# A change to a kernel

A Trainium2 kernel in Tile. Each change is traced through the code before it is run; then its result is given, and at the end why.

## The inputs

From the reference program:

~~~python
D_MODEL = 1024
BATCH = 1
SEQ = 1024
DEPTH = 1
DEC_BATCH = 8
DEC_SEQ = 8
PAST_LEN = 8192
PAGE_SIZE = 128
SGU_WIDTH = D_MODEL
SGU_GROUPS = 4
SGU_CHUNK = 128
MLSTM_WIDTH = D_MODEL
MLSTM_HEADS = 4
MLSTM_DK = MLSTM_WIDTH // MLSTM_HEADS
MLSTM_DV = MLSTM_WIDTH // MLSTM_HEADS
MLSTM_CHUNK = 128
POOL_WIDTH = D_MODEL
POOL_WINDOWS = (2, 4, 8, 16)
POOL_GROUPS = 4
POOL_BUF = 15
N_BRANCH = 3
EPS = 1e-6
IN_SIZES = (N_BRANCH * D_MODEL, SGU_WIDTH, SGU_WIDTH, SGU_WIDTH,
            MLSTM_WIDTH, MLSTM_WIDTH, MLSTM_WIDTH, MLSTM_WIDTH, MLSTM_WIDTH,
            MLSTM_HEADS, MLSTM_HEADS, POOL_WIDTH, POOL_WIDTH)
N_IN = sum(IN_SIZES)
kernel_name = "gated_sgu_mlstm_pool_decoder_step"
_first_inputs = setup_inputs
_narrow_inputs = setup_inputs
~~~

The reference program's inputs, by name, type and shape:

~~~text
x_prompt: float32 [1, 1024, 1024]
x_sample: float32 [8, 8, 1024]
c_prompt: float32 [1, 1024]
c_sample: float32 [8, 1024]
state_mlstm_C: float32 [1, 8, 4, 256, 256]
state_mlstm_n: float32 [1, 8, 4, 256]
state_mlstm_m: float32 [1, 8, 4]
state_pool: float32 [1, 8, 15, 1024]
w_mod: float32 [1, 1024, 3072]
b_mod: float32 [1, 3072]
norm_g: float32 [1, 1024]
w_in: float32 [1, 1024, 13320]
b_if: float32 [1, 8]
sgu_ln_g: float32 [1, 1024]
sgu_ln_b: float32 [1, 1024]
w_sgu: float32 [1, 4, 128, 128]
b_sgu: float32 [1, 4, 128]
mlstm_norm_g: float32 [1, 1024]
w_pool: float32 [1, 4, 256, 256]
pool_scale: float32 [1, 1024]
w_br_a: float32 [1, 1024, 1024]
w_br_b: float32 [1, 1024, 1024]
w_br_c: float32 [1, 1024, 1024]
w_out: float32 [1, 1024, 1024]
final_norm_g: float32 [1024]
~~~

## The kernel

This version passes the check below. Parts that the changes do not touch are left out, as marked.

~~~python
import numpy as np
import concourse.bacc as bacc
import concourse.bass as bass
import concourse.tile as tile
from concourse import mybir
from concourse.bass_utils import run_bass_kernel_spmd
F32 = mybir.dt.float32
F32R = mybir.dt.float32r
AF = mybir.ActivationFunctionType
ALU = mybir.AluOpType
PSUM = bass.MemoryType.PSUM
DRAM = bass.MemoryType.DRAM
D = 1024
TP = 1024
NB = 8
TS = 64
T = TP + TS
NH = 4
KT = 8
EPS = 1e-6
NEG = -1e30
GROUPS = ((0, 364), (364, 362), (726, 362))
# ... lines 23 to 27 left out
PW = 264
HT = 272
MG7 = 5
PACE = 1.5
class Stream:
# ... lines 33 to 41 left out
        self.live = 0
        self.units = 0
# ... lines 44 to 46 left out
    def add(self, src, cols=256, seven=False):
# ... lines 48 to 55 left out
    def raw(self, name):
        self.live += 1
        return self.kb.wraw.tile([128, 528], F32, tag="raw", name=self.kb.nm(name))
    def load(self):
        if self.nload >= len(self.loads):
            return
        p, q = self.loads[self.nload]
        t = p["raw"][q] = self.raw("raw")
        if p["seven"]:
            kh, f = ((0, 0), (0, 1), (1, 1), (1, 0))[q]
            self.kb.nc.sync.dma_start(t[:, :512], p["src"][kh, f])
        else:
            c = p["cols"]
            self.kb.nc.sync.dma_start(t[:, : 2 * c].rearrange("p (k c) -> p k c", c=c), p["src"][:, q * 2 : q * 2 + 2, :])
        self.nload += 1
    def fetch(self, want):
        while self.nload < min(want, len(self.loads)):
            if self.live >= self.RAW - 1 and self.nload >= self.steps[self.nprep][2]:
                p, j, _ = self.steps[self.nprep]
# ... lines 75 to 77 left out
    def flush(self):
        if self.pending is not None:
            lo, src, hi = self.pending
            self.pending = None
            self.kb.V.tensor_tensor(out=lo, in0=src, in1=hi.bitcast(F32), op=ALU.subtract)
    def step(self):
# ... lines 84 to 89 left out
        raw = p["raw"]
        n = 512 if p["seven"] else 2 * p["cols"]
        V = kb.V
# ... lines 93 to 110 left out
        hi, lo = (kb.wsp.tile([128, 528], F32R, tag="u", name=kb.nm(x))[:, :n] for x in ("whi", "wlo"))
# ... lines 112 to 124 left out
        if self.pending is not None and any(self.pending[0] is u[1] for u in p["u"][:n]):
            self.flush()
    def part(self, p, which, k, cols):
# ... lines 128 to 130 left out
    def used(self, p):
        self.units -= len(p["u"])
class Builder:
# ... lines 134 to 138 left out
        self.V = tc.nc.vector
        self.A = tc.nc.scalar
        self.G = tc.nc.gpsimd
        self.PE = tc.nc.tensor
        self.S = tc.nc.sync
        self.side = []
# ... lines 145 to 149 left out
    def nm(self, s):
        self.uid += 1
        return f"{s}_{self.uid}"
    def slot(self, shape, dt=F32, name="s"):
        n = int(np.prod(shape[1:]))
        assert n <= SW, shape
        t = self.slots.tile([128, SW], dt, tag="s", name=self.nm(name))
        v = t[: shape[0], :n]
        if len(shape) == 3:
            v = v.rearrange("p (a b) -> p a b", b=shape[2])
        elif len(shape) == 4:
            v = v.rearrange("p (a b c) -> p a b c", b=shape[2], c=shape[3])
        return v
    def ps(self):
        return self.psum.tile([128, 512], F32, tag="ps", name=self.nm("ps"))
    def const(self, shape, name, dt=F32):
        return self.consts.tile(shape, dt, name=name)
    def cload(self, key, shape=None, src=None):
        src = self.i[key] if src is None else src
        t = self.const(list(shape or src.shape), "c_" + key)
        self.S.dma_start(t, src)
        return t
    def split(self, src, hi, lo):
        self.A.copy(hi, src)
        self.V.tensor_tensor(out=lo, in0=src, in1=hi.bitcast(F32), op=ALU.subtract)
# ... lines 175 to 179 left out
        self.G.tensor_tensor(out=y, in0=x, in1=self.mhalf[:p, :n], op=ALU.pow)
    def rsqrt_end(self, y, x, t):
        self.V.scalar_tensor_tensor(out=t, in0=y, scalar=-0.5, in1=x, op0=ALU.mult, op1=ALU.mult)
        self.V.tensor_tensor(out=t, in0=t, in1=y, op=ALU.mult)
        self.V.scalar_tensor_tensor(out=y, in0=t, scalar=1.5, in1=y, op0=ALU.add, op1=ALU.mult)
    def tick(self, n=1):
        self.advance(self.side2)
        self.owed += n
        while self.owed >= 1:
            self.owed -= 1
            self.advance(self.side)
    @staticmethod
    def advance(lane):
        while lane:
            try:
                next(lane[0])
                return
            except StopIteration:
                lane.pop(0)
    def drain(self):
        while self.side or self.side2:
            self.advance(self.side)
            self.advance(self.side2)
    def prep_some(self, panel, u, total):
        self.st.flush()
        want = -(-NQ * (u + 2) // max(1, total - 1))
        nxt = self.st.queue.index(panel) + 1
        if nxt < len(self.st.queue):
# ... lines 208 to 217 stand in the diff
            fs = slice(f * 128, f * 128 + 128)
            trip = ((0, ah), (0, al), (1, ah))
            for j, (w, a) in enumerate(trip):
                self.PE.matmul(ps[:, :n], part(panel, w, k, fs), a[:, g0 : g0 + n],
                               start=(k == 0 and j == 0), stop=(k == nk - 1 and j == 2))
        if kouter:
            pss = [self.ps() for _ in units]
            for k in range(nk):
                if hook is not None:
                    hook(k)
                for (f, g), p in zip(units, pss):
                    mms(p, f, g, k)
                self.prep_some(panel, k, nk)
            self.st.used(panel)
            for (f, g), p in zip(units, pss):
                evac(f, g, p[:, : GROUPS[g][1]])
            return
        for u, (f, g) in enumerate(units):
            p = self.ps()
            for k in range(nk):
                mms(p, f, g, k)
                if k == nk // 2 - 1:
                    self.tick(self.pace / 2)
# ... lines 241 to 246 stand in the diff
        part = self.st.part
        cs = slice(0, cols)
        for u, t in enumerate(order):
            p = self.ps()
            if t < 8:
                ts = slice(t * 128, t * 128 + 128)
                for k in range(KT):
                    ah, al = acts[k]
                    for j, (a, w) in enumerate(((ah, 0), (ah, 1), (al, 0))):
                        self.PE.matmul(p[:, :cols], a[:, ts], part(panel, w, k, cs),
                                       start=(k == 0 and j == 0), stop=(k == KT - 1 and j == 2))
                    if k == 3:
                        self.tick(self.pace / 2)
                evac(t, p[:, :cols])
            else:
                for k in range(KT):
                    for j in range(2):
                        self.PE.matmul(p[:, :cols], stack[:, k, :], part(panel, j, k, cs),
                                       start=(k == 0 and j == 0), stop=(k == KT - 1 and j == 1))
                r = self.tmp.tile([64, PW], F32, tag="smp", name=self.nm("smp"), bufs=2)
                self.A.copy(r[:, :cols], p[64:128, :cols])
# ... lines 268 to 273 left out
    def seven(self, panel, B, evac, scale=None):
        V, A, PE, st = self.V, self.A, self.PE, self.st
# ... lines 276 to 280 left out
        cut = lambda n: bank[n][:, :, :HT]
        def temp(name):
            return self.tmp.tile([128, 2 * HT], F32, tag="tt", name=self.nm(name), bufs=5).rearrange("p (g n) -> p g n", g=2)
# ... lines 284 to 333 left out
            tc.tile_pool(name="wraw", bufs=Stream.RAW) as self.wraw,
            tc.tile_pool(name="wsp", bufs=2 * Stream.UNITS) as self.wsp,
            tc.tile_pool(name="tmp", bufs=3) as self.tmp,
            tc.tile_pool(name="slots", bufs=34) as self.slots,
# ... lines 338 to 343 left out
    def body(self):
        i = self.i
        self.st = st = Stream(self)
        pan = {}
# ... lines 348 to 363 left out
        self.pan = pan
        self.qd = self.dtile([8, 128, T], "qd")
# ... lines 366 to 378 left out
        self.gated = self.dtile([9, D], "gated")
        tc = self.tc
        with tc.tile_pool(name="psumA", bufs=8, space=PSUM) as self.psum:
            self.start()
        with tc.tile_pool(name="pairs", bufs=1, space=PSUM) as self.pairs:
            self.seven_panels()
        with tc.tile_pool(name="psumB", bufs=8, space=PSUM) as self.psum:
# ... lines 386 to 388 left out
    def start(self):
        i, V, A, G, PE, S = self.i, self.V, self.A, self.G, self.PE, self.S
        smp = slice(TP, T)
        bview = lambda ap: ap.rearrange("p (b j) -> p b j", j=8)
        bcol = lambda ap: ap.unsqueeze(2).to_broadcast([128, 8, 8])
        cnt = {}
# ... lines 395 to 416 stand in the diff
        G.memset(zero, 0.0)
        def keep_warm(n=4):
            p = self.ps()
            for _ in range(n):
                PE.matmul(p[:64, :64], zero, zero, start=True, stop=True)
        keep_warm(20)
        self.mhalf = self.const([128, 16], "mhalf")
        G.memset(self.mhalf, -0.5)
        ones = self.const([128, 1], "ones")
        G.memset(ones, 1.0)
        self.scs = self.slot([128, KT, 64], F32R, name="scs")
        V.tensor_copy(self.scs, zero.unsqueeze(1).to_broadcast([128, KT, 64]))
        sc = self.const([128, KT, 9], "sc")
# ... lines 430 to 437 stand in the diff
        rs = self.const([128, 9], "rs")
# ... lines 439 to 476 stand in the diff
                if n < 4:
                    V.tensor_scalar(am[:, k, :], v, bmod[:, 1, k : k + 1], ng[:, k : k + 1], ALU.add, ALU.mult)
                else:
# ... lines 480 to 510 stand in the diff
            if part == "high" and k == 0:
                sums.append([self.ps() for _ in range(6)])
            ah, al = xsp[k]
            for u in range(6):
                f, (g0, m) = u // 3, GROUPS[u % 3]
                fs = slice(f * 128, f * 128 + 128)
                for j, (ww, a) in enumerate(((1, al),) if part == "low" else ((1, ah), (0, ah))):
                    PE.matmul(sums[-1][u][:, :m], self.st.part(w, 1 - ww, k, fs), a[:, g0 : g0 + m],
# ... lines 519 to 563 stand in the diff
                    G.dma_start(self.b12d[k, j], t[:, 2 * HT :].bitcast(F32))
        def shift_split():
            self.scs2 = self.slot([128, KT, 64], F32R, name="scs2")
            V.tensor_copy(self.scs2, zero.unsqueeze(1).to_broadcast([128, KT, 64]))
            A.copy(self.scs2[:, :, 0:9], sm)
            V.tensor_tensor(out=self.scs2[:, :, 32:41], in0=sm, in1=self.scs2[:, :, 0:9].bitcast(F32), op=ALU.subtract)
        def shift_mm():
            w = (w0, w1)[nxt("sh")]
            p = self.ps()
            for k in range(KT):
                for j in range(2):
                    PE.matmul(p[:64, :256], self.scs2[:, k, :], self.st.part(w, j, k, slice(0, 256)),
                              start=(k == 0 and j == 0), stop=(k == KT - 1 and j == 1))
# ... lines 577 to 587 stand in the diff
        def raw_rows():
# ... lines 589 to 667 stand in the diff
        t2 = [t[:, half] for t in self.t2[j // 2]]
        self.split(b1, *t2)
        self.t4[j] = b0
        lo, up = slice(0, W), slice(W, T)
        both = lambda t, s: tuple(x[:, s] for x in t)
        self.B[1][j] = both(self.h[j], lo)
        self.B[2][j] = both(self.h[j + 4], lo)
        self.B[3][j] = both(self.h[j + 4], up)
        self.B[4][j] = both(self.h[j], up)
        self.B[5][j] = both(t13, lo)
        self.B[6][j] = tuple(t2)
        self.B[7][j] = both(t13, up)
        yield
    def put_t4(self, j):
        self.split(self.t4.pop(j), *self.B[4][j])
    def seven_panels(self):
        V, A, G, S = self.V, self.A, self.G, self.S
        W = 2 * HT
        view = lambda t: t.rearrange("p (g n) -> p g n", g=2)
        for nm_, n in self.SEVEN:
            if nm_ != "za":
                rows = {}
            def row(f, t, rows=rows):
# ... lines 691 to 697 left out
            def evac(f, t, src, nm_=nm_):
                d = row(f, t)
                if nm_ == "k":
                    if (f, t) == (0, 0):
                        A.mul(d, src, 0.0625)
                    else:
                        A.copy(d, src)
                    done(self.kd, f)
                elif nm_ == "u":
                    A.activation(d, src, AF.Gelu_apprx_tanh)
                elif nm_ == "mg":
                    A.activation(d, src, AF.Tanh, scale=0.5)
                    done(self.mgd, f)
                else:
                    x = self.tmp.tile([128, W], F32, tag="tt", name=self.nm("ev"), bufs=5)
                    x = view(x) if nm_ == "za" else d
                    A.activation(x, src, AF.Tanh, scale=0.5)
# ... lines 715 to 718 left out
            self.seven(self.pan[nm_, n], self.B, evac, 0.0625 if nm_ == "k" else None)
        for j in range(4):
            for m in range(2):
                S.dma_start(self.h[j][m][:, W:].bitcast(F32), self.b12d[j, m])
        self.hs = self.slot([128, KT, 128], F32R, name="hstack")
        for k in (4, 5, 6, 7, 0, 1, 2, 3):
            hh, hl = self.h[k]
# ... lines 726 to 743 stand in the diff
        row = self.slot([9, D], name="gate")
        bm = self.slot([9, D], name="bgate")
        S.dma_start(bm, i["bmodg"].partition_broadcast(9))
        def load(n):
            if n == 4:
                return None
            w = []
            for j in range(2):
                raw = self.slot([128, 4, 256], name="wg")
                S.dma_start(raw, i["w_mod"][8 + n][:, j * 4 : j * 4 + 4, :])
                w.append([raw, None, None])
            return w
        nxt = load(0)
        yield
        for n in range(4):
            w = nxt
            for j in range(2):
                w[j][1:] = [self.slot([128, 4, 256], F32R, name="wgs") for _ in range(2)]
                self.split(*w[j])
                yield
            nxt = load(n + 1)
            yield
            p = self.ps()
            for k in range(KT):
                for j in (1, 2):
                    PE.matmul(p[:64, :256], self.scs[:, k, :], w[k // 4][j][:, k % 4, :],
                              start=(k == 0 and j == 1), stop=(k == KT - 1 and j == 2))
            r = row[:, n * 256 : n * 256 + 256]
            self.A.copy(r, p[32:41, :256])
            V.tensor_tensor(out=r, in0=r, in1=p[0:9, :256], op=ALU.add)
            V.tensor_tensor(out=r, in0=r, in1=bm[:, n * 256 : n * 256 + 256], op=ALU.add)
            yield
        V.tensor_scalar(row, row, 0.5, None, ALU.mult)
        self.G.dma_start(self.gated, row)
        self.scs = None
        yield
    def inputs_of_mixers(self):
        i, V, A, G, S = self.i, self.V, self.A, self.G, self.S
        self.w_sguT = self.slot([128, NH, 128], name="sgc")
        self.bsgu = self.slot([128, 8, 128], name="bsgu")
        S.dma_start(self.w_sguT, i["w_sguT"])
        self.w_sguS = self.cload("w_sguS")
        cm = self.slot([128, 128], name="keep")
        S.dma_start(cm, i["keep"])
        cms = self.slot([64, 64], name="keepS")
        S.dma_start(cms, i["keepS"])
        for j in range(2):
            S.dma_start(self.bsgu.rearrange("p (g j) t -> p g j t", j=2)[:, :, j, :], i["b_sgu"].partition_broadcast(128))
        self.maskp = self.cload("maskp")
        self.masks = self.cload("masks")
        self.bmask = self.cload("bmask")
        self.bif = self.cload("b_ifT")
        self.sm0 = self.cload("state_mT")
        self.n0 = self.cload("state_nT")
        self.ngc = self.cload("mnorm_gT")
        self.psc = self.cload("pool_scaleT")
        self.invc = self.const([128, NH, 16], "invc")
        S.dma_start(self.invc, i["invcnt"].partition_broadcast(128))
        for g in range(NH):
# ... lines 803 to 807 left out
        self.drain()
        self.pool_branch()
        self.pace = PACE
        self.gsb = self.const([128, 9, 8], "gsb")
        for n in range(4):
            self.a_panel(self.pan["v", n], self.h, self.hs, self.evac_tok(n, self.vd, "copy"),
                         cols=264 if n == 0 else 256)
            if n == 0:
                self.side += [self.gen_gates(), self.gen_sgu(), self.gen_gate(), self.gen_sample(), self.gen_prompt()]
        for n in range(4):
            self.a_panel(self.pan["ob", n], self.h, self.hs, self.evac_tok(n, self.od, "tanh"))
        self.hs = None
    def evac_tok(self, n, dst, kind):
        V, A = self.V, self.A
        st = {}
        def evac(t, src):
# ... lines 824 to 846 left out
    def gen_sgu(self):
        i, V, A, G, PE, S = self.i, self.V, self.A, self.G, self.PE, self.S
# ... lines 849 to 854 left out
        rs = self.const([128, 9], "ln_rs")
        rt = self.const([128, 9], "ln_rt")
        def load(t):
            m = 128 if t < 8 else 64
            a = self.slot([128, D], name="va")
            S.dma_start(a[:m], self.vad[t * 128 : t * 128 + m])
            return a
# ... lines 862 to 887 left out
        def bias(t, s, b, p):
# ... lines 889 to 899 left out
        a, nxt = load(0), load(1)
# ... lines 901 to 908 left out
        for t in range(9):
# ... lines 910 to 929 left out
            a, nxt = nxt, after
# ... lines 931 to 933 left out
    def gen_gates(self):
        i, V, A, G, PE, S = self.i, self.V, self.A, self.G, self.PE, self.S
        row = lambda nm_: self.slot([NH, T], name=nm_)
# ... lines 937 to 940 left out
        for which, dst in ((0, ir), (1, fr)):
# ... lines 942 to 950 left out
        ab = row("ab")
        V.scalar_tensor_tensor(out=ab, in0=fr, scalar=-1.0, in1=fr, op0=ALU.mult, op1=ALU.max)
        A.activation(ab, ab, AF.Exp, scale=-1.0)
        yield
        A.activation(ab, ab, AF.Ln, bias=1.0)
        V.scalar_tensor_tensor(out=fr, in0=fr, scalar=0.0, in1=ab, op0=ALU.min, op1=ALU.subtract)
# ... lines 957 to 960 left out
        V.tensor_tensor(out=ir, in0=ir, in1=b, op=ALU.subtract)
# ... lines 962 to 965 left out
        mc = self.const([NH, 17], "mc")
# ... lines 967 to 989 left out
        V.tensor_tensor(out=dec, in0=mc[:, :16], in1=me, op=ALU.subtract)
        A.activation(dec, dec, AF.Exp)
        G.dma_start(self.decd, dec)
        V.tensor_tensor(out=mns, in0=me[:, 8:16], in1=b[:, TP + 7 : T : 8], op=ALU.add)
# ... lines 994 to 1001 left out
        V.tensor_tensor(out=b, in0=b, in1=m, op=ALU.add)
        A.activation(b, b, AF.Exp, scale=-1.0)
# ... lines 1004 to 1030 left out
    def pool_branch(self):
        i, V, A, G, S = self.i, self.V, self.A, self.G, self.S
# ... lines 1033 to 1035 left out
        for g in range(4):
# ... lines 1037 to 1042 left out
            def evac_p(f, gr, ps, g=g, pbs=pbs, pss=pss):
                g0, n = GROUPS[gr]
# ... lines 1045 to 1060 left out
            def gen_pool(g=g, w=w, pbs=pbs, pss=pss, wsl=wsl):
                pooled = {}
                gates = {}
                for f in range(2):
                    pb, sb = pbs[f], pss[f]
                    cur, cs = pb, sb
                    bufs = [self.slot([128, 16 + TP], name="pa") for _ in range(2 if w > 2 else 1)]
# ... lines 1068 to 1121 left out
    def merge_gates(self):
        V, A, G, S = self.V, self.A, self.G, self.S
# ... lines 1124 to 1144 left out
        self.acts[x] = []
        self.raws = []
# ... lines 1147 to 1156 left out
        lo = self.slot([128, T], F32R, name="ylo")
        raw = lo.bitcast(F32)
# ... lines 1159 to 1172 left out
        def hook(k):
            if k > 0:
                self.prep_load(x)
                if k > 1:
                    self.prep_split(x)
        return hook
    def lstm_tail(self, c, m, t1, st6, den, h0=0, nh=NH):
        V, G = self.V, self.G
        sm = self.tmp.tile([128, 8, NH], F32, tag="lsm", name=self.nm("lsm"), bufs=2)
# ... lines 1182 to 1184 left out
        r, v, rs, rt = (sm[:m, j, :nh] for j in range(4))
        V.tensor_tensor(out=r, in0=den[:m, :nh], in1=self.cols[:m, 1, c, h0 : h0 + nh], op=ALU.max)
        V.reciprocal(r, r)
        V.tensor_tensor(out=v, in0=r, in1=r, op=ALU.mult)
        V.tensor_tensor(out=v, in0=v, in1=mv[:m, :nh, 1], op=ALU.mult)
# ... lines 1190 to 1193 left out
        V.tensor_tensor(out=rs, in0=rs, in1=r, op=ALU.mult)
# ... lines 1195 to 1198 left out
        V, G, PE = self.V, self.G, self.PE
# ... lines 1200 to 1211 left out
        rb = self.slot([128, 2, NH, m], name="rb")
# ... lines 1213 to 1215 left out
    def gen_prompt(self):
        V, A, G, PE, S = self.V, self.A, self.G, self.PE, self.S
        C = [self.slot([128, 2, 2, 258], name="C") for _ in range(2)]
# ... lines 1219 to 1256 left out
            x["ps"] = self.ps()
# ... lines 1258 to 1270 left out
            V.tensor_tensor(out=E, in0=x["ps"][:, :256].rearrange("p (h t) -> p h t", t=128), in1=E, op=ALU.mult)
# ... lines 1272 to 1323 left out
        nxt = loads(0)
# ... lines 1325 to 1370 left out
    def gen_sample(self):
        i, V, A, G, PE, S = self.i, self.V, self.A, self.G, self.PE, self.S
        m, c, t0 = TS, 8, TP
# ... lines 1374 to 1376 left out
        rb = self.weights_rows(c, m, t0, self.masks)
# ... lines 1378 to 1382 left out
        V.tensor_tensor(out=rb[:m, 0], in0=rb[:m, 0], in1=self.masks.unsqueeze(1).to_broadcast([m, NH, m]), op=ALU.add)
# ... lines 1384 to 1394 left out
        V.tensor_tensor(out=E[:, 1], in0=p[:m, : NH * m].rearrange("p (h t) -> p h t", t=m), in1=E[:, 0], op=ALU.mult)
# ... lines 1396 to 1405 left out
        for j in range(2):
# ... lines 1407 to 1409 left out
            for h in range(2):
                A.activation(kw[:, 2 * j + h, :], p[:m, h * 256 : h * 256 + 256], AF.Copy,
                             scale=self.cols[:m, 2, c, 2 * j + h : 2 * j + h + 1])
# ... lines 1413 to 1421 left out
        t1 = self.slot([64, NH, 258], name="t1")
# ... lines 1423 to 1439 left out
        def load(n):
            if n >= 16:
                return
            h, b2 = divmod(n, 4)
            Ct = pair[n] = self.slot([128, 2, 2, 258], name="C0")
            for b in range(2):
                S.dma_start(Ct[:, b, :, 0:256], i["state_C"][2 * b2 + b, h].rearrange("(d p) e -> p d e", p=128))
            G.tensor_copy(Ct[:, :, :, 256], self.n0[:, h, 2 * b2 : 2 * b2 + 2, :])
            G.memset(Ct[:, :, :, 257:258], 0.0)
# ... lines 1449 to 1468 left out
            u = self.tmp.tile([64, PW], F32, tag="smp", name=self.nm("smp"), bufs=2)
# ... lines 1470 to 1515 left out
        t1 = t2
# ... lines 1517 to 1521 left out
    def finish(self):
        i, V, A, G, S = self.i, self.V, self.A, self.G, self.S
# ... lines 1524 to 1528 left out
        for xi, x in enumerate((2, 0, 1)):
            for n in range(4):
                mg = {}
                def load(f, x=x, xi=xi, n=n, mg=mg):
                    mg[f] = self.slot([128, T], name="mgr")
                    S.dma_start(mg[f], self.mgd[x * 8 + 2 * n + f])
                    if xi == 2:
                        merged[2 * n + f] = self.slot([128, T], F32R, name="merged")
                        S.dma_start(merged[2 * n + f].bitcast(F32), self.merd[2 * n + f])
                def evac(f, g, ps, x=x, xi=xi, n=n, mg=mg, load=load):
                    g0, w = GROUPS[g]
# ... lines 1540 to 1548 left out
                    elif xi == 2:
                        lo = merged[ft]
# ... lines 1551 to 1558 left out
                acts = self.acts[x]
                if n == 2 and xi == 0:
                    self.side2.append(self.prep_y(0))
                if n == 3 and xi == 1:
                    self.drain()
# ... lines 1564 to 1575 left out
        self.acts = None
        acts = [mh[k] for k in range(KT)]
# ... lines 1578 to 1614 left out
        order = (8, 0, 1, 2, 3, 4, 5, 6, 7)
        for n in range(4):
            cs = slice(n * 256, n * 256 + 256)
            def evac(t, src, n=n, cs=cs):
# ... lines 1619 to 1624 left out
                tt = self.tmp.tile([128, 2 * HT], F32, tag="tt", name=self.nm("tt"), bufs=5)
                V.tensor_tensor(out=tt[:m, :256], in0=gt[:m, cs], in1=src, op=ALU.mult)
                V.tensor_tensor(out=x, in0=x, in1=tt[:m, :256], op=ALU.add)
                t2 = self.tmp.tile([128, 2 * HT], F32, tag="tt", name=self.nm("tt"), bufs=5)
                A.activation(t2[:m, :256], x, AF.Square, accum_out=ssq[:m, t, n : n + 1])
                if n == 3:
                    if t != order[0] and not last:
                        final(order[order.index(t) - 1], 1)
                    final(t, 0)
                G.tensor_tensor(out=x, in0=x, in1=fg[:m, cs], op=ALU.mult)
            self.a_panel(self.pan["out", n], acts, mstack, evac, order=order if n == 3 else range(9))
        final(order[-1], 1)
# ... lines 1637 to 1639 left out
_n = 0
for _name, _c0, _cnt in _BLOCKS:
    _PANEL[_name] = _n
    _n += _cnt
Builder.PANEL = _PANEL
Builder.SEVEN = tuple((b, n) for b in ("k", "zb", "zc") for n in range(4)) + tuple(
# ... lines 1646 to 1656 stand in the diff
    f = np.float32
    L = {}
    tok = np.concatenate([a["x_prompt"][0], a["x_sample"].reshape(TS, D)], 0)
    L["x_tok"] = tok
    L["xT"] = tok.T.reshape(8, 128, T)
    c = np.concatenate([a["c_prompt"], a["c_sample"]], 0)
    L["cT"] = c.T.reshape(8, 128, 9).transpose(1, 0, 2)
    wm = a["w_mod"][0]
    sel = np.zeros((64, 9), f)
    sel[np.arange(9), np.arange(9)] = 1.0
    sel[32 + np.arange(9), np.arange(9)] = 1.0
    L["sel"] = sel
    def panels(w):
        n = w.shape[1] // 256
        return w.reshape(8, 128, n, 256).transpose(2, 1, 0, 3)
    L["w_mod"] = panels(wm)
    bm = a["b_mod"][0]
    L["bmodT"] = bm[:2048].reshape(2, 8, 128).transpose(2, 0, 1)
    L["bmodg"] = bm[2048:]
    feat = lambda v: v.reshape(8, 128).T
    L["norm_gT"] = feat(a["norm_g"][0])
    wi = a["w_in"][0]
    L["w_in"] = panels(np.concatenate([wi[:, c0 : c0 + 256 * n] for _, c0, n in _BLOCKS], 1))
    c0 = {b: c for b, c, _ in _BLOCKS}
    w7 = np.concatenate([wi[:, c0[b] : c0[b] + 1024] for b in ("k", "zb", "zc", "u", "za")]
                        + [wi[:, : 256 * MG7]], 1)
    L["w_in7"] = w7.reshape(2, 4, 128, 20 + MG7, 2, 128).transpose(3, 0, 4, 2, 1, 5).reshape(20 + MG7, 2, 2, 128, 512)
    v0 = np.concatenate([wi[:, 8192:8448], wi[:, 11264:11272]], 1)
    L["w_v0"] = v0.reshape(8, 128, 264).transpose(1, 0, 2)
    L["w_br"] = np.concatenate([panels(a[n][0]) for n in ("w_br_a", "w_br_b", "w_br_c")], 0)
    L["w_out"] = panels(a["w_out"][0])
# ... lines 1688 to 1726 left out
    L = _layout(inputs)
# ... lines 1728 to 1751 left out
~~~

## The check

Each version is built for the chip and then run in the instruction-level simulator with its race detector on. The run must end, and the outputs must be finite and agree with the reference within bounds. A version can fail by a data race, a semaphore race, a deadlock, NaN or inf, wrong values, a read of memory that it has not written, or a refusal by the build. The simulator fills memory that was never written with NaN and refuses most reads of bytes that still belong to an earlier tile. Tile gives a tile its slot at its first write; tiles of one tag take their slots in the order in which the code first writes them, while other ready work may be reordered; a deadlock over slots is found when the kernel is built. The race detector takes semaphore waits and drains, with what follows from them, as order. Queue order serves between TensorE's matmuls and transposes, except in the row-tile case below; on another engine it does not order a compute instruction's write after an earlier compute instruction's read, whatever the distance. It also counts as data races, when nothing orders them, two engines on one PSUM bank and 32-partition quadrant, reads included; two matmuls from different row tiles of one tiling mode into one bank and quadrant; and two Pool instructions in which different Q7 cores both read or both write the same 16 partitions, the cores being counted from each operand's start partition. A wait on an engine's compute instruction covers its earlier compute instructions. Most reads of SBUF or PSUM bytes last written under another tensor's name are refused, padding included.

## Change 1, to the kernel above

~~~diff
--- before.py
+++ after.py
@@ -208,10 +208,10 @@
             p = self.st.queue[nxt]
             while len(p["u"]) < min(NQ, want) and self.st.units < self.st.UNITS:
                 self.st.step()
-    def b_panel(self, panel, acts, evac, nk=KT, kouter=False, hook=None):
+    def b_panel(self, panel, acts, evac, nk=KT, kouter=False, hook=None, order=(0, 1, 2, 3, 4, 5)):
         self.st.need(panel)
         part = self.st.part
-        units = [(f, g) for f in range(2) for g in range(3)]
+        units = [divmod(u, 3) for u in order]
         def mms(ps, f, g, k):
             g0, n = GROUPS[g]
             ah, al = acts[k]
@@ -241,6 +241,8 @@
             evac(f, g, p[:, : GROUPS[g][1]])
             self.prep_some(panel, u, len(units))
             self.tick(self.pace / 2)
+            if hook is not None:
+                hook(u)
         self.st.used(panel)
     def a_panel(self, panel, acts, stack, evac, cols=256, order=range(9)):
         self.st.need(panel)
@@ -395,22 +397,20 @@
         def nxt(key):
             cnt[key] = cnt.get(key, 0) + 1
             return cnt[key] - 1
-        raws, wsp, pmod, xs, xsp = {}, {}, {}, {}, {}
+        raws, xs, sqs, xsp = {}, {}, {}, {}
+        self.xs = xs
         panels = (4, 5, 6, 7, 0, 1, 2, 3)
         def mod_load():
             n = nxt("ml")
             raws[n] = [self.slot([128, 4, 256], name="ss") for _ in range(2)]
-            m = 4 if n else 2
-            for j in range(0, KT, m):
-                S.dma_start(raws[n][j // 4][:, j % 4 : j % 4 + m], i["w_mod"][panels[n]][:, j : j + m, :])
+            for j in range(2):
+                S.dma_start(raws[n][j], i["w_mod"][panels[n]][:, 4 * j : 4 * j + 4, :])
         def x_load():
             k = nxt("xl")
             xs[k] = self.slot([128, T], name="x")
             S.dma_start(xs[k], i["xT"][k])
-        cT = self.slot([128, KT, 9], name="cT")
+        cT = self.const([128, KT, 9], "cT")
         S.dma_start(cT, i["cT"])
-        mod_load()
-        sel = self.cload("sel")
         bmod = self.cload("bmodT")
         ng = self.cload("norm_gT")
         zero = self.zero = self.const([128, 64], "zero")
@@ -430,8 +430,7 @@
         A.activation(sc, cT, AF.Tanh, scale=0.5)
         V.scalar_tensor_tensor(out=sc, in0=sc, scalar=1.0, in1=cT, op0=ALU.add, op1=ALU.mult)
         V.tensor_scalar(sc, sc, 0.5, None, ALU.mult)
-        A.copy(self.scs[:, :, 0:9], sc)
-        V.tensor_tensor(out=self.scs[:, :, 32:41], in0=sc, in1=self.scs[:, :, 0:9].bitcast(F32), op=ALU.subtract)
+        V.tensor_scalar(bmod[:, 1, :], bmod[:, 1, :], 1.0, None, ALU.add)
         am = self.const([128, KT, 9], "am")
         sm = self.const([128, KT, 9], "sm")
         acc = []
@@ -439,38 +438,15 @@
         w0, w1 = self.pan["q", 0], self.pan["q", 1]
         sums, rows, turned, sw, rb = [], [], [], [], []
         self.h = []
-        def mod_split():
-            n, j = divmod(nxt("ms"), 2)
-            raw = raws[n][j]
-            hi = self.slot([128, 4, 256], F32R, name="ssh")
-            lo = self.slot([128, 4, 256], F32R, name="ssl")
-            m = 4 if n else 2
-            for q in range(0, 4, m):
-                self.split(*(x[:, q : q + m] for x in (raw, hi, lo)))
-            wsp.setdefault(n, []).append((hi, lo))
-            if j:
-                raws.pop(n)
-        def mod_mul():
+        def mod():
             n = nxt("mm")
-            p = pmod[n] = self.ps()
-            w = wsp.pop(n)
-            for kk in range(KT):
-                for j in range(2):
-                    PE.matmul(p[:64, :256], self.scs[:, kk, :], w[kk // 4][j][:, kk % 4, :],
-                              start=(kk == 0 and j == 0), stop=(kk == KT - 1 and j == 1))
-        def mod_copy():
-            n = nxt("mc")
-            t = self.tmp.tile([64, PW], F32, tag="smp", name=self.nm("smp"), bufs=2)
-            A.copy(t[:, :256], pmod[n][:64, :256])
-            pmod[n] = t
-        def mod_turn():
-            n = nxt("mt")
-            t = pmod.pop(n)
+            raw = raws.pop(n)
             p = self.ps()
-            if n == 0:
-                V.tensor_scalar(bmod[:, 1, :], bmod[:, 1, :], 1.0, None, ALU.add)
             for j in range(2):
-                PE.matmul(p[:, j * 16 : j * 16 + 9], t[:, j * 128 : j * 128 + 128], sel, start=True, stop=True)
+                v = p[:, j * 16 : j * 16 + 9]
+                for kk in range(KT):
+                    PE.matmul(v, raw[kk // 4][:, kk % 4, j * 128 : j * 128 + 128], sc[:, kk, :], start=(kk == 0),
+                              stop=(kk == KT - 1))
             for j in range(2):
                 k = 2 * (n % 4) + j
                 v = p[:, j * 16 : j * 16 + 9]
@@ -480,31 +456,33 @@
                     V.tensor_scalar(sm[:, k, :], v, bmod[:, 0, k : k + 1], None, ALU.add)
         def square():
             k = nxt("sq")
+            sqs[k] = self.slot([128, T], name="sq")
+            A.activation(sqs[k], xs[k], AF.Square)
+        def square_sum():
+            k = nxt("us")
+            sq = sqs.pop(k)
             if k == 0:
-                acc.append(self.slot([128, T], name="acc"))
-                A.activation(acc[0], xs[k], AF.Square)
-            else:
-                sq = self.slot([128, T], name="sq")
-                A.activation(sq, xs[k], AF.Square)
-                G.tensor_tensor(out=acc[0], in0=acc[0], in1=sq, op=ALU.add)
-        def x_scale(on_act):
-            k = nxt("xa")
-            x = xs[k]
-            V.tensor_tensor(out=bview(x[:, smp]), in0=bview(x[:, smp]), in1=bcol(am[:, k, 1:9]), op=ALU.mult)
-            if on_act:
-                A.activation(x[:, :TP], x[:, :TP], AF.Copy, scale=am[:, k, 0:1])
-            else:
-                V.tensor_scalar(x[:, :TP], x[:, :TP], am[:, k, 0:1], None, ALU.mult)
+                acc.append(self.ps())
+            for t in range(9):
+                m = 128 if t < 8 else 64
+                PE.matmul(acc[0][:m, t : t + 1], sq[:, t * 128 : t * 128 + m], ones, start=(k == 0 and t == 0),
+                          stop=(k == KT - 1), skip_group_check=True)
         def x_high():
             k = nxt("xh")
+            x = xs[k]
             hi = self.slot([128, T], F32R, name="xhi")
-            A.copy(hi, xs[k])
+            A.activation(hi[:, :TP], x[:, :TP], AF.Copy, scale=am[:, k, 0:1])
+            V.tensor_tensor(out=bview(x[:, smp]), in0=bview(x[:, smp]), in1=bcol(am[:, k, 1:9]), op=ALU.mult)
+            A.copy(hi[:, smp], x[:, smp])
             xsp[k] = [hi, None]
         def x_low():
             k = nxt("xlo")
-            lo = self.slot([128, T], F32R, name="xlo")
-            V.tensor_tensor(out=lo, in0=xs[k], in1=xsp[k][0].bitcast(F32), op=ALU.subtract)
-            xsp[k][1] = lo
+            x = xs[k]
+            hi = xsp[k][0]
+            lo = xsp[k][1] = self.slot([128, T], F32R, name="xlo")
+            V.scalar_tensor_tensor(out=lo[:, :TP], in0=x[:, :TP], scalar=am[:, k, 0:1], in1=hi[:, :TP].bitcast(F32),
+                                   op0=ALU.mult, op1=ALU.subtract)
+            V.tensor_tensor(out=lo[:, smp], in0=x[:, smp], in1=hi[:, smp].bitcast(F32), op=ALU.subtract)
         def mms(part):
             n = nxt(part)
             w, k = (w0, w1)[n // KT], n % KT
@@ -519,45 +497,42 @@
                               start=(k == 0 and part == "high" and j == 0), stop=(k == KT - 1 and part == "low"))
             if n >= KT and part == "low":
                 xsp[k] = None
-            if n == KT - 1 and part == "low":
-                self.st.units -= 4
-        def rms_sum():
-            p = self.ps()
-            for t in range(9):
-                m = 128 if t < 8 else 64
-                PE.matmul(p[:m, t : t + 1], acc[0][:, t * 128 : t * 128 + m], ones, start=True, stop=True)
+        def rms():
+            p = acc.pop()
             ms = self.const([128, 9], "ms")
             rt = self.const([128, 9], "rt")
             V.memset(ms, 1.0)
             V.tensor_scalar(ms[:, :8], p[:, :8], 1.0 / D, EPS, ALU.mult, ALU.add)
             V.tensor_scalar(ms[:64, 8:9], p[:64, 8:9], 1.0 / D, EPS, ALU.mult, ALU.add)
             self.rsqrt(rs, ms, rt)
-            acc.clear()
+            rb.append(self.slot([128, T], name="rb"))
         def rms_rows():
-            rb.append(self.slot([128, T], name="rb"))
-            for b in range(3):
-                p = self.ps()
-                n = 0
-                for t in range(4 * b, min(9, 4 * b + 4)):
-                    m = 128 if t < 8 else 64
-                    PE.matmul(p[:, n : n + m], rs[:m, t : t + 1].to_broadcast([m, 128]), self.ident[:m, :m],
-                              start=True, stop=True)
-                    n += m
-                A.copy(rb[0][:, b * 512 : b * 512 + n], p[:, :n])
-        def h_scale(eng):
-            x = xs[nxt("hs")]
-            eng.tensor_tensor(out=x, in0=x, in1=rb[0], op=ALU.mult)
+            b = nxt("rr")
+            t0, t1 = ((0, 4), (4, 9))[b]
+            ps = [self.ps() for _ in range(-(-(t1 - t0) // 4))]
+            for t in range(t0, t1):
+                m = 128 if t < 8 else 64
+                o = (t - t0) % 4 * 128
+                PE.matmul(ps[(t - t0) // 4][:, o : o + m], rs[:m, t : t + 1].to_broadcast([m, 128]), self.ident[:m, :m],
+                          start=True, stop=True)
+            for q, p in enumerate(ps):
+                o = (t0 + 4 * q) * 128
+                n = min(t1 * 128, o + 512, T) - o
+                A.copy(rb[0][:, o : o + n], p[:, :n])
+        def h_scale():
+            k = nxt("hs")
+            x = xs[k]
+            V.scalar_tensor_tensor(out=x[:, :TP], in0=x[:, :TP], scalar=am[:, k, 0:1], in1=rb[0][:, :TP], op0=ALU.mult,
+                                   op1=ALU.mult)
+            V.tensor_tensor(out=x[:, smp], in0=x[:, smp], in1=rb[0][:, smp], op=ALU.mult)
+            V.tensor_tensor(out=bview(x[:, smp]), in0=bview(x[:, smp]), in1=bcol(sm[:, k, 1:9]), op=ALU.add)
         def h_make():
             k = nxt("hm")
-            x = xs.pop(k)
-            V.tensor_tensor(out=bview(x[:, smp]), in0=bview(x[:, smp]), in1=bcol(sm[:, k, 1:9]), op=ALU.add)
+            x = xs[k]
             hh = self.slot([128, T], F32R, name="hhi")
             hl = self.slot([128, T], F32R, name="hlo")
-            A.activation(hh[:, :TP], x[:, :TP], AF.Identity, bias=sm[:, k, 0:1])
-            A.copy(hh[:, smp], x[:, smp])
-            V.scalar_tensor_tensor(out=hl[:, :TP], in0=x[:, :TP], scalar=sm[:, k, 0:1], in1=hh[:, :TP].bitcast(F32),
-                                   op0=ALU.add, op1=ALU.subtract)
-            V.tensor_tensor(out=hl[:, smp], in0=x[:, smp], in1=hh[:, smp].bitcast(F32), op=ALU.subtract)
+            A.activation(x[:, :TP], x[:, :TP], AF.Identity, bias=sm[:, k, 0:1])
+            self.split(x, hh, hl)
             self.h.append((hh, hl))
             if k < 4:
                 for j, t in enumerate((hh, hl)):
@@ -577,11 +552,12 @@
             t = self.tmp.tile([64, PW], F32, tag="smp", name=self.nm("smp"), bufs=2)
             A.copy(t[:, :256], p[:64, :256])
             turned.append(t)
+            self.st.units -= 4
         def shift_turn():
             t = turned.pop(0)
             p = self.ps()
             for j in range(2):
-                PE.matmul(p[:, j * 16 : j * 16 + 9], t[:, j * 128 : j * 128 + 128], sel, start=True, stop=True)
+                PE.matmul(p[:, j * 16 : j * 16 + 9], t[:, j * 128 : j * 128 + 128], self.sel, start=True, stop=True)
             r = self.tmp.tile([128, 2, 9], F32, tag="sw", name=self.nm("sw"), bufs=2)
             V.tensor_copy(r, p[:, 0:32].rearrange("p (f x) -> p f x", x=16)[:, :, 0:9])
             sw.append(r)
@@ -589,79 +565,76 @@
             r = [self.slot([128, T], name="row") for _ in range(2)]
             for u in range(6):
                 f, (g0, n) = u // 3, GROUPS[u % 3]
-                if u % 2:
-                    V.tensor_copy(r[f][:, g0 : g0 + n], sums[-1][u][:, :n])
+                d = r[f][:, g0 : g0 + n]
+                if rows:
+                    V.tensor_tensor(out=d, in0=sums[-1][u][:, :n], in1=rb[0][:, g0 : g0 + n], op=ALU.mult)
+                elif u % 2:
+                    V.tensor_copy(d, sums[-1][u][:, :n])
                 else:
-                    A.copy(r[f][:, g0 : g0 + n], sums[-1][u][:, :n])
+                    A.copy(d, sums[-1][u][:, :n])
             rows.append(r)
         def finish_rows(n):
-            for f in range(2):
-                G.tensor_tensor(out=rows[n][f], in0=rows[n][f], in1=rb[0], op=ALU.mult)
+            shift_turn()
             yield
             for f in range(2):
                 r = rows[n][f]
+                if n == 0:
+                    V.tensor_tensor(out=r, in0=r, in1=rb[0], op=ALU.mult)
                 A.activation(r[:, :TP], r[:, :TP], AF.Identity, bias=sw[n][:, f, 0:1])
                 V.tensor_tensor(out=bview(r[:, smp]), in0=bview(r[:, smp]), in1=bcol(sw[n][:, f, 1:9]), op=ALU.add)
                 G.dma_start(self.qd[2 * n + f], r)
                 yield
             rows[n] = None
-            if n:
+            if n == 0:
                 self.scs2 = None
                 rb.clear()
-        def late_const():
-            self.ident = self.cload("ident")
         ops = {
-            "1": mod_load, "2": x_load, "3": self.st.load, "4": late_const,
-            "w": keep_warm, "S": mod_split, "M": mod_mul, "C": mod_copy, "T": mod_turn,
-            "Q": square, "A": lambda: x_scale(True), "V": lambda: x_scale(False), "H": x_high, "L": x_low,
-            "W": self.st.step, "P": lambda: mms("high"), "R": lambda: mms("low"),
-            "e": rms_sum, "f": rms_rows, "v": lambda: h_scale(V), "g": lambda: h_scale(G), "m": h_make,
-            "z": shift_split, "s": shift_mm, "t": shift_turn, "r": raw_rows,
+            "1": mod_load, "2": x_load, "3": self.st.load, "w": keep_warm, "M": mod, "Q": square, "U": square_sum,
+            "H": x_high, "L": x_low, "W": self.st.step, "P": lambda: mms("high"), "R": lambda: mms("low"),
+            "e": rms, "f": rms_rows, "v": h_scale, "m": h_make, "z": shift_split, "s": shift_mm, "r": raw_rows,
         }
         self.st.ahead = 1
-        for what in (self.PLAN_0 + self.PLAN_1).replace(" ", ""):
+        for n, what in enumerate((self.PLAN_0 + self.PLAN_1).replace(" ", "")):
             ops[what]()
+            if n == 5:
+                self.sel = self.cload("sel")
+                self.ident = self.cload("ident")
+                self.scs_from = sc
+                A.copy(self.scs[:, :, 0:9], sc)
+                V.tensor_tensor(out=self.scs[:, :, 32:41], in0=sc, in1=self.scs[:, :, 0:9].bitcast(F32), op=ALU.subtract)
         self.st.ahead = 3
-        self.st.used(w1)
         self.st.defer = True
-        self.side = [finish_rows(0), finish_rows(1), self.gen_factors(0), self.gen_factors(1)]
         self.B = {n: [None] * 4 for n in range(1, 8)}
         self.t2 = {}
         self.t4 = {}
+        self.side = [finish_rows(0), finish_rows(1)] + [self.gen_factors(j) for j in range(4)]
         self.pace = 2
         self.b_panel(self.pan["q", 2], self.h, self.evac_rows(2, self.qd))
-        self.drain()
-        def hook(k):
-            for j in range(2):
-                if k == j + 1:
-                    self.put_t4(j)
-            if k in (1, 3):
-                self.side = [self.gen_factors(2 + k // 2)]
-            self.tick(2)
-            if k in (5, 6):
-                self.put_t4(k - 3)
-        self.b_panel(self.pan["q", 3], self.h, self.evac_rows(3, self.qd), kouter=True, hook=hook)
-        self.drain()
+        while len(self.side) > 2:
+            self.advance(self.side)
+        def hook(u):
+            if u == 3:
+                self.drain()
+            if u > 3:
+                for j in range(2):
+                    self.put_t4(2 * u - 8 + j)
+        self.b_panel(self.pan["q", 3], self.h, self.evac_rows(3, self.qd), hook=hook, order=(2, 5, 1, 4, 0, 3))
+        self.xs = None
         self.pace = 1
     def gen_factors(self, j):
         V, A = self.V, self.A
         W = 2 * HT
-        ab = []
-        for k in (j, j + 4):
-            hh, hl = self.h[k]
-            t = self.slot([128, T], name="fac")
-            V.tensor_tensor(out=t, in0=hh.bitcast(F32), in1=hl.bitcast(F32), op=ALU.add)
-            ab.append(t)
-            yield
-        a, b = ab
+        a, b = self.xs.pop(j), self.xs.pop(j + 4)
         a0, a1, b0, b1 = a[:, :W], a[:, W:], b[:, :W], b[:, W:]
         V.tensor_tensor(out=a0, in0=a1, in1=a0, op=ALU.subtract)
         V.tensor_tensor(out=a1, in0=b1, in1=a1, op=ALU.subtract)
+        yield
         V.tensor_tensor(out=b1, in0=b1, in1=a0, op=ALU.subtract)
         V.tensor_tensor(out=b0, in0=b0, in1=b1, op=ALU.subtract)
         yield
         t13 = [self.slot([128, T], F32R, name="t13") for _ in range(2)]
         self.split(a, *t13)
+        yield
         if j % 2 == 0:
             self.t2[j // 2] = [self.slot([128, T], F32R, name="t2") for _ in range(2)]
         half = slice((j % 2) * W, (j % 2) * W + W)
@@ -726,18 +699,16 @@
             A.copy(self.hs[:, k, 0:64], hh[:, TP:T].bitcast(F32))
             G.tensor_copy(self.hs[:, k, 64:128], hl[:, TP:T].bitcast(F32))
         self.B = None
-    def evac_rows(self, n, dst, scale=None):
+    def evac_rows(self, n, dst):
         st = {}
         def evac(f, g, ps):
             g0, w = GROUPS[g]
-            if g == 0:
-                st[f] = self.slot([128, T], name="row")
-            if scale is None:
-                self.A.copy(st[f][:, g0 : g0 + w], ps)
-            else:
-                self.A.mul(st[f][:, g0 : g0 + w], ps, scale)
-            if g == 2:
-                self.G.dma_start(dst[2 * n + f], st.pop(f))
+            if f not in st:
+                st[f] = [self.slot([128, T], name="row"), 0]
+            self.A.copy(st[f][0][:, g0 : g0 + w], ps)
+            st[f][1] += 1
+            if st[f][1] == 3:
+                self.G.dma_start(dst[2 * n + f], st.pop(f)[0])
         return evac
     def gen_gate(self):
         i, V, S, PE = self.i, self.V, self.S, self.PE
@@ -1646,11 +1617,10 @@
     (b, n) for n in range(4) for b in ("u", "za")) + tuple(("mg", n) for n in range(MG7))
 Builder.PANEL7 = {b: 4 * n for n, b in enumerate(("k", "zb", "zc", "u", "za", "mg"))}
 Builder.PLAN_0 = (
-    "wSS3w21M2W2CT1QVwSH4SL2wPQMV2Q1CWTHR21VSPHLSPMQ3Q2RVHLRLCTPVWSRHL23SPWQQMC3RVTHAHLLwPRQV3H"
-    "LPSSRPR1WS3"
+    "1223w 1223QQwMHHWLLw 1223UUQQMPHHWPLLRR 1223UUQQMPHHWPLLRR 13UUQQMPHHWPLLRR 13UUWPPRRe"
 )
 Builder.PLAN_1 = (
-    "rW13SeSM1CPP3MS3PCfRTSgMCgPWSvRgTMgCRTvRTPzmWRmsmgPmPWmWgPRRmtms3R3WmW3tr"
+    "r13WMfPR fW13MPRvm PRvmWPRvmM 33PRvm33PRvmMzs PRvmWWPRvmsWW vmr"
 )
 def _layout(x):
     a = {k: np.asarray(v) for k, v in x.items()}
~~~

### Trace

1. The hunks, in order.
 - `b_panel` gains `order`, and calls `hook(u)` after each unit.
 - `cT` moves to `consts`; `sel` and `ident` load at n==5; `bmod` gets its +1 early.
 - `mod` replaces split/mul/copy/turn with direct fp32 matmuls into columns 0..8 and 16..24 of one bank.
 - Sum of squares moves to PE, in one `acc` bank.
 - `x_high`/`x_low` fold in `am`; `rms_rows` takes two calls; `h_scale`/`h_make` keep `x`.
 - Units are freed in `shift_mm`; the second `raw_rows` multiplies by `rb`.
 - The q2/q3 tail, `gen_factors`, `evac_rows` and both plans change.

2. Plan counts. "1": six in PLAN_0, two in PLAN_1, so 8. "M": 4 + 4. "2": 8. Q, U, H, L: 8 each. P and R: 8 + 8. v, m: 8. W: 5 + 7. No `raws`, `xs` or `sqs` index runs out.

3. Are `am` and `sm` written before use? M(0) precedes H for k=0,1, and each later group has M before `HH`. For `sm`, M(4) and M(5) precede the first `vm`; M(6) precedes k=3,4; M(7) precedes `z` and k=5,6,7. k=4 needs M(6), which is there. Q(k) comes before H(k), so the squares read `x` before H scales its sample columns.

4. `mod`: stationary `raw[kk // 4][:, kk % 4, ...]` is [128,128] and moving `sc[:, kk, :]` is [128,9], both SBUF F32. Group j=1's start clears the bank's bits, but group j=0 has already ended. VectorE reads follow both groups in the trace. The output is feature by token, the layout the old turn gave.

5. `acc` bits. Start is only at k=0, t=0, with m=128, so all four quadrants of the bank are cleared. Columns 1..8 then find clear bits and overwrite, and k=1..7 add. The Trainium skill's PSUM page gives exactly this: without the first flag a matmul overwrites where the bit is clear and adds where it is set. Column 8 uses 64 partitions, and `rms` reads `p[:64, 8:9]`. Other tiles' starts fall in other banks.

6. PSUM banks. PLAN_0: acc 1 + sums 6 + one for M or w = 8. `e` and `r` release seven. PLAN_1: the first `f` takes 1 and gives it back after its copy; then P(8) takes 6 and the second `f` takes ceil(5/4)=2, total 8. `sums` keeps old tiles referenced, and so did the passing code with 12 tiles for 8 banks; release therefore follows accesses, not Python references.

7. `rms_rows`. b=0 writes columns 0..511. b=1: q=0 has o=512, n=512; q=1 has o=1024, n=min(1152,1536,1088)-1024=64. `rb` is full before the first `v`, and `ident` was loaded at n==5. The first `raw_rows` has `rows` empty and does not read `rb`.

8. Arithmetic. `hi`=x·am rounded and `lo`=x·am−hi; sample columns are scaled in place first. `h_scale` multiplies prompt columns by am and rb, but sample columns only by rb since they already carry am. L(k) is traced before v(k). `rows[1]` is multiplied by `rb` in `raw_rows`, `rows[0]` in `finish_rows(0)`: once each. `scs2` was consumed by both `s` calls before it is dropped.

9. Slots in the plan. After g5: scs 1 + x 8 + xsp 16 + raws 2 + sq 2 = 29. Then load 31, UU 29, `r` 31, "1" 33, which is within the 34 bufs; the `rb` tile made in `e` takes its slot only at its first write, in `f`. M brings 31, the first `f` 32, R(8) 30, load 32, M 30, and it stays at or below 31 to the end (scs 1, x 8, h 16, rb 1, scs2 1, rows 4).

10. Weight units. P needs unit k//2. g2's W serves k=0,1, g3's k=2,3, g4's k=4,5, g5's k=6,7. W5..W8 give w1's four before its k=0,2,4,6. At first `s` 8 units are live; the old plan reached 12 steps less 4, also 8. Two `units -= 4` replace `used(w1)` and the old one. smp: `turned` holds two tiles in a tag of 2, and the old `pmod` users are gone. Raw loads lead steps by at most 4 as printed; the rest of `step` is left out.

11. Tail, q2. pace 2 gives two advances a unit, 12 in all: both `finish_rows` end by the seventh, rows 4 and rb/scs2 go, and gf0 plus part of gf1 run. The `while` then ends gf1. Live: scs 1, h 16, t13 4, t2 2, b 2, x 4 = 29.

12. Tail, q3, units (0,2),(1,2),(0,1),(1,1),(0,0),(1,0). Rows f0 and f1 both open. gf2 adds t13 2 and t2 2 while its `a` dies: 34 with row f1. gf3's t13 then wants slots 35 and 36. Deadlock? The blocked writes wait for any two releases. `put_t4(0)` and `put_t4(1)` read b of gf0 and gf1, write existing `h` tiles, and depend only on earlier matmuls; row f0 ends with unit 4's copy and its DMA. None needs a new slot or a gf3 result, and other ready work may pass a blocked write. Before `a3` dies two slots are needed and at least three can come. No cycle; it costs delay.

13. Does `put_t4` spoil `h` for q3? It writes columns 544..1087 after u=4. The unit left, (1,0), reads 0..363. Units of g=1 (364..725) and g=2 are traced earlier, so Tile makes the write wait for them. The b12d stores from `h_make` are earlier too, and `seven_panels` reloads that half.

14. `gen_factors` now uses `x`, full 1088 columns, with the shift added in place before `split`. The in-place steps match the old ones on hh+hl. `t4[0..3]` exist at u=4 because `drain()` runs at u=3. `xs` is popped for j and j+4, all eight.

15. `evac_rows` counts three parts per f before the DMA, so the order does not matter. Its `scale` argument is unused in printed calls. Does the new `hook(u)` hit `finish`? That call's lines are left out, so nothing rests on it. `cT` adds 288 bytes of constants; the total cannot be formed.

16. Weighing. No access is unordered and no read precedes its write. The riskiest place is gf3's t13 over 34 slots, closed by `self.put_t4(2 * u - 8 + j)` and row releases that do not depend on it. The next is the shared-bank `acc`, closed by `start=(k == 0 and t == 0)`. The forecast is a pass, with the slot pressure as the residual risk.

Verdict before the run: it passes the check (chance of passing: 75 in 100).

### Result

The version deadlocked.

~~~text
DeadlockException: Deadlock detected!
Tile t13_194_1430 (needed by I-1432, InstTensorCopy from kernel.py::173) is waiting for a slot of tag 's' of pool 'slots' (bufs=34); all of that tag's slots are held by hhi_102_782, hhi_104_810, hhi_108_842, hhi_113_893, hhi_117_925, hhi_123_993, hhi_129_1027, hhi_137_1062, hlo_103_783, hlo_105_811, hlo_109_843, hlo_114_894, hlo_118_926, hlo_124_994, hlo_130_1028, hlo_138_1063, row_174_1338, row_187_1386, scs_2_170, t13_166_1251, t13_167_1252, t13_171_1303, t13_172_1304, t13_182_1353, t13_183_1354, t2_168_1268, t2_169_1269, t2_185_1370, t2_186_1371, x_12_207, x_27_266, x_28_268, x_48_378, x_49 [cut]
Tile raw_213_1601 (needed by I-1602, InstDMACopy from kernel.py::66) is waiting for a slot of tag 'raw' of pool 'wraw' (bufs=7); all of that tag's slots are held by raw_156_1160, raw_162_1201, raw_177_1343, raw_178_1345, raw_193_1428, raw_210_1595, sum_179_1348.
If the tiles on a line above must be live at the same time, raise bufs= for their tag or give some of them another tag.
  line 1705, in kernel: with tile.TileContext(nc) as tc:
~~~

## Trying a fix

Step 12 met this place but counted on relief that did not come. The listed names, cut after `x_49`, are 16 `hhi`/`hlo`, two `row`, one `scs`, six `t13`, four `t2` and five `x`: 34, all the slots. The `x` are b0, b1, b2, a3 and b3. `tick` runs the fourth `gen_factors` to its `t13` after unit 2. The copy into `t13_194` waits on ScalarE; b0 and b1 are freed only by `put_t4`, and the rows by `evac` copies, all traced later on ScalarE. The run shows that none of these releases had come. `raw_213`, on the other tag, is likely a consequence. The change set this off by placing every `put_t4` after that generator. A repair must free two slots beforehand; unit 3 ends the reads of columns from 364, so three `put_t4` can precede it.

~~~diff
--- before.py
+++ after.py
@@ -608,15 +608,18 @@
         self.t2 = {}
         self.t4 = {}
-        self.side = [finish_rows(0), finish_rows(1)] + [self.gen_factors(j) for j in range(4)]
+        self.side = [finish_rows(0), finish_rows(1)] + [self.gen_factors(j) for j in range(3)]
         self.pace = 2
         self.b_panel(self.pan["q", 2], self.h, self.evac_rows(2, self.qd))
-        while len(self.side) > 2:
+        while len(self.side) > 1:
             self.advance(self.side)
         def hook(u):
             if u == 3:
                 self.drain()
-            if u > 3:
-                for j in range(2):
-                    self.put_t4(2 * u - 8 + j)
+                for j in range(3):
+                    self.put_t4(j)
+                self.side = [self.gen_factors(3)]
+                self.drain()
+            if u == 4:
+                self.put_t4(3)
         self.b_panel(self.pan["q", 3], self.h, self.evac_rows(3, self.qd), hook=hook, order=(2, 5, 1, 4, 0, 3))
         self.xs = None
~~~

Before the last `t13` pair the 34 live tiles fall by b0, b1 and b2 to 31; the pair makes 33 and a3's end leaves 32. Those releases now need only earlier instructions. The third generator still peaks at 34, which the failed build already reached. The early writes cover columns 544 to 1087, and the units left read 0 to 363. No space is added. The remaining risk is a fault that the deadlock hid, in the raw tiles or a race. Chance of passing: 77 in 100.

The patched version passed the check.

The run confirms that the patch removes the deadlock; it was not run on a chip. The cure orders `put_t4` for the first three factors before the fourth `gen_factors`, and adds no slot. That generator is now traced after unit 3; in the change it began at the end of unit 1. The holders show that none of these releases had finished; that ScalarE's order held them back is inferred, since the message does not name that link. ScalarE alone does not make the releases: a row's also needs its Pool `dma_start`, and b0's and b1's the VectorE subtraction in `split`. Freeing two slots was also not the only possible repair: the message offers a larger `bufs`, for which the space cannot be formed from the printed lines.

## Why change 1 failed

The deciding rule is the check's: a deadlock over slots is found when the kernel is built. Tiles of one tag are first written in code order, so a write that finds the tag full needs a release that can still come. Before the change, the hook's `put_t4(0)` and `put_t4(1)` preceded the start of `gen_factors(3)`, and `kouter=True` opened the rows only after all k.

On a chip. The build stops while the instructions are being ordered, so no program exists and nothing reaches a chip.

The trace in hindsight. Step 12 went wrong. It found the place and the right number, "gf3's t13 then wants slots 35 and 36", then closed it with "other ready work may pass a blocked write". That the releasing copies could pass was assumed without asking which engine issues them. The printed code shows `self.A.copy(hi, src)` in `split`, used by the blocked write and by `put_t4`, and `self.A.copy(st[f][0]...)` for the row. All are ScalarE instructions, and those that would release a slot are traced after the blocked one.

Step 16 then named `put_t4(2 * u - 8 + j)` as the closing line, although it is traced only after the blocked write. The `while` that ends gf1 also runs gf2's first part, since `advance` goes on to the next generator, and gf3's `t13` comes at the end of unit 2.

To carry over. When a change lets a tag ask for more tiles than `bufs`, check that enough releases can come without the blocked first write. Releases that need only instructions traced before that write are the sure ones. Do not count on one traced after it, above all on the same engine, unless the code shows that it can go first. Freedom to reorder ready work does not by itself close a count of 36 against 34.
